# A change to a kernel

A Trainium2 kernel in raw Bass. Each change is traced through the code before it is run; then its result is given, and at the end why.

## The inputs

From the reference program:

~~~python
D_MODEL = 2048
BATCH = 1
SEQ = 256
DEPTH = 1
MEM_LEN = 256
EPS = 1e-6
POOL_WINDOWS = (2, 4, 8, 16)
POOL_GROUP_DIM = D_MODEL // 8
POOL_DIM = POOL_GROUP_DIM * len(POOL_WINDOWS)
HGRN_DK = 128
HGRN_DV = 128
HGRN_HEADS = D_MODEL // 256
HGRN_DIM = HGRN_HEADS * HGRN_DK
MIX_DIM = POOL_DIM + HGRN_DIM
IN_DIM = POOL_DIM + 4 * HGRN_DIM
CHUNK = 64
XATTN_HEADS = 4
XATTN_HEAD_DIM = D_MODEL // XATTN_HEADS
N_GROUPS = 4
EXPERTS_PER_GROUP = 4
N_EXPERTS = N_GROUPS * EXPERTS_PER_GROUP
TOP_K_INNER = 2
D_EXPERT = D_MODEL // 4
DEPTH_2 = 2
GRID_W = 64
D_MIX = D_MODEL
N_MIXERS = 4
D_GROUP = D_MIX // N_MIXERS
HEAD_DIM = 64
N_NA_HEADS = D_GROUP // HEAD_DIM
N_RET_HEADS = D_GROUP // HEAD_DIM
N_FFT_GROUPS = 4
FFT_GROUP_DIM = D_GROUP // N_FFT_GROUPS
NA_KH_MAX = 8
NA_KW = 16
RET_CHUNK = 128
CONV_WIDTH = 31
ROPE_BASE = 10000.0
N_IN_PIECES = 13
D_IN = N_IN_PIECES * D_GROUP
_drawn_inputs = setup_inputs
def setup_inputs(seed=0):
    out = dict(first_inputs(seed))
    for name, value in second_inputs(seed + 1).items():
        if name != "x":
            out[name + "_2"] = value
    return out
def setup_inputs(seed=0):
    import zlib
    import numpy as np
    out = dict(_drawn_inputs(seed))
    spreads = {}
    factors = {'norm_mix': 2.734,
     'pool_scale': 3.293,
     'hgrn_norm': 3.107,
     'norm_xattn': 4.638,
     'norm_mem': 8.0,
     'norm_ffn': 3.586,
     'norm_g_2': 8.0,
     'b_ada_2': 6.231,
     'na_rel_bias_2': 8.0,
     'conv_b_2': 8.0,
     'conv_ln_g_2': 8.0,
     'conv_ln_b_2': 8.0,
     'final_g_2': 5.522}
    for name, (base, spread) in spreads.items():
        noise = np.random.default_rng([zlib.crc32(name.encode()), seed]).standard_normal(out[name].shape)
        drawn = base * np.exp(spread * noise) if base else spread * noise
        out[name] = __import__('jax').numpy.asarray(drawn.astype(out[name].dtype))
    for name, factor in factors.items():
        out[name] = (out[name] * factor).astype(out[name].dtype)
    return out
~~~

## The kernel

This version passes the check below. Parts that the changes do not touch are left out, as marked.

~~~python
from contextlib import ExitStack
import numpy as np
import concourse.bass as bass
from concourse import mybir
F32 = mybir.dt.float32
F16 = mybir.dt.float16
I32 = mybir.dt.int32
ALU = mybir.AluOpType
ACT = mybir.ActivationFunctionType
AX = mybir.AxisListType
P = 128
T = 256
TT = T // P
D = 2048
KC = D // P
EPS = 1e-6
W_SCALE = 256.0
BLK = 2048
RAW = 4
ROOMS = RAW + 4
SPL = 2
# ... lines 22 to 29 left out
X_DH = D // X_HEADS
GROUPS, PER_GROUP = 4, 4
N_EXP = GROUPS * PER_GROUP
D_EXP = 512
TILES = 4
SLOT = P // 2
SPARE = 3
# ... lines 37 to 39 left out
GATE_UP = 2 * PER_GROUP * 8
MOE_STEPS = GATE_UP + 4 * PER_GROUP * 2
LAYERS = 2
PIECES = 13
Z_ORDER = [10, 11, 2, 3, 4, 6, 7, 8, 0, 5, 12, 1, 9]
# ... lines 45 to 52 left out
DH = 64
FOLD, MIRROR = P // 2, T // 2 + 1
NEG = -1.0e30
def constants():
# ... lines 57 to 65 left out
    half = DH // 2
# ... lines 67 to 82 left out
    out["spare"] = np.tile(np.repeat(np.arange(SPARE), GROUPS - 1), (P, 1))
# ... lines 84 to 99 left out
    for name, n, split in STREAM:
# ... lines 101 to 108 left out
def raw_rooms():
    (first, _, n), total = places()["moe"], sum(n for _, n, _ in STREAM)
    rooms, uses, last = [], [0] * ROOMS, [-1] * ROOMS
# ... lines 112 to 122 left out
def ada_plan():
    at, count = {}, [0]
# ... lines 125 to 137 left out
    for ph in ("wq", "wv"):
# ... lines 139 to 151 left out
    for ph, steps in ada_plan().items():
# ... lines 153 to 159 left out
    for name, n, split in STREAM:
# ... lines 161 to 165 left out
def build(nc, A, table, const_at, columns, router, out):
    ctx = ExitStack()
    with ctx:
        def sb(name, shape, dt=F32):
            return ctx.enter_context(nc.sbuf_tensor(name, shape, dt))
        sems = {}
        def S(name):
            if name not in sems:
                sems[name] = ctx.enter_context(nc.semaphore(name))
            return sems[name]
        raw_full = [S(f"raw_full{j}") for j in range(ROOMS)]
        raw_taken = [S(f"raw_taken{j}") for j in range(ROOMS)]
        rooms = raw_rooms()
        hi_done = S("hi_done")
        block_done = [S(f"block_done{j}") for j in range(SPL)]
# ... lines 181 to 185 left out
        w_hi = sb("w_hi", [P, SPL, BLK], F16)
        w_lo = sb("w_lo", [P, SPL, BLK], F16)
        XT = sb("XT", [P, KC, T])
        H = sb("H", [P, 2 * BLK])
        xh = H[:, 0:BLK].bitcast(F16).rearrange("p (c t) -> p c t", t=T)
        xl = H[:, BLK:2 * BLK].bitcast(F16).rearrange("p (c t) -> p c t", t=T)
        Z = sb("Z", [P, 52, T])
        Y = sb("Y", [P, KC, T])
# ... lines 194 to 198 left out
        SM = sb("SM", [P, 64])
# ... lines 200 to 218 left out
        raw_at = [raw[:, r, :] for r in range(RAW)] + [w3, Yf[:, 0:BLK], Yf[:, BLK:2 * BLK], Zf[:, 40 * T:48 * T]]
# ... lines 220 to 227 left out
        eps = sb("eps", [P, 1])
        one_h = sb("one_h", [P, 1], F16)
        ada_hi = sb("ada_hi", [P, ADA_N], F16)
        NS = sb("NS", [P, 3, T])
        ssum, nstd, rstd = NS[:, 0, :], NS[:, 1, :], NS[:, 2, :]
        RW = sb("RW", [P, KC, GROUPS + N_EXP])
        RT = sb("RT", [P, 224])
        OWNER = sb("OWNER", [P, SPARE], I32)
        PT = sb("PT", [P, TILES + 1, T], F16)
        MOD = sb("MOD", [P, LAYERS, 3 * KC])
        GAIN = sb("GAIN", [P, KC])
        LG = sb("LG", [P, 96])
        NAS = sb("NAS", [P, 32])
# ... lines 241 to 255 left out
        GB = ctx.enter_context(nc.psum_tensor("GB", [P, 4, 512], F32))
        MB = ctx.enter_context(nc.psum_tensor("MB", [P, 4, 512], F32))
        MM_AT = {"ga": 0, "pt": KC, "tr": KC + 4, "un": KC + 4 + 4 * TILES}
# ... lines 259 to 265 stand in the diff
        def turned_at(k):
            return slice(k * P, min(k * P + P, ROWS_SORTED))
# ... lines 268 to 281 left out
        def const(name, rows=P):
            at, n = const_at[name]
# ... lines 284 to 289 left out
        def col(name, i=0, n=1):
            return PC[:, row_at[name] + i:row_at[name] + i + n]
        def chunks(ap):
            return ap.rearrange("p (c t) -> p c t", t=T)
        at = places()
        uses = bank_uses()
        Zn = Z[:, 32:48, :]
# ... lines 297 to 299 left out
        INV = 1.0 / W_SCALE
# ... lines 301 to 330 left out
        def where(ph, j):
            b, s, _ = at[ph]
            if ph in ("z0", "z1"):
                return b + j + (j > FFT_AFTER) + (j > PW_AFTER), s + j
            if ph == "w_in":
                return b + j + (j > POOL_AFTER), s + j
            return b + j, s + j
# ... lines 338 to 342 left out
        K_MAJOR = ("w_in", "w_out", "z0", "z1")
        def piece_end(ph, i, u):
            return 2 + u if i == 0 and ph in K_MAJOR else 4 * i + 2 * u + 1
        def done(eng, ph, j, i=0):
            s = where(ph, j)[1]
            eng.wait_ge(block_done[s % SPL], s // SPL + 1 + 2 * i)
# ... lines 349 to 365 left out
        SQ, SQG = Z[:, 16:32, :], Z[:, 32:48, :]
        block = ctx.enter_context(nc.Block())
        @block.sync
        def _(sp):
# ... lines 370 to 433 left out
            for l in range(LAYERS):
                def small_weights(m):
                    if m == FFT_AFTER:
                        load(f"fft{l}", 0, A["w_fft_2"][l])
                        if l:
                            sp.wait_ge(S("small_mm"), 1)
                        sp.dma_start(NYQ[:, :], A["w_nyq"][l]).then_inc(S("small_in"), 16)
                    if m == PW_AFTER:
                        load(f"pw{l}", 0, A["conv_w_pw_2"][l])
# ... lines 443 to 452 stand in the diff
            gp.memset(eps[:, :], EPS).then_inc(S("fills"), 1)
            gp.memset(one_h[:, :], 1.0).then_inc(S("fills"), 1)
            gp.wait_ge(S("fills"), 3)
            gp.wait_ge(S("sq"), 4)
            gp.dma_start(RW[:, :, :].rearrange("p c n -> p (c n)"), router).then_inc(S("router_in"), 16)
            for k, name in enumerate(("ret_logit_fwd_2", "ret_logit_bwd_2")):
                gp.dma_start(LG[:, 16 * k:16 * k + 16], A[name].rearrange("a b -> (a b)").partition_broadcast(P)).then_inc(S("logits_in"), 16)
            gp.wait_ge(ada_mm, 1)
            gp.memset(w3, 0.0).then_inc(S("bd_zeros"), 1)
# ... lines 462 to 466 left out
            def trailing(k, c, e):
                src, dst = (u if k == 0 else sums_at[(k - 1) % 2]), sums_at[k % 2]
# ... lines 469 to 472 left out
            def pooled(g):
# ... lines 474 to 479 left out
                gp.tensor_tensor(Y[:, 2 * g:2 * g + 2, :], tr, u[:, 2 * g:2 * g + 2, :], ALU.subtract).then_inc(S("pooled"), 1)
# ... lines 481 to 492 left out
            pooled(3)
            gp.wait_ge(S("mix_lo"), 4)
            gp.dma_start(Yf, A["mem"]).then_inc(S("mem_in"), 16)
            gp.wait_ge(ada_used[1], 7 * ADA_STEPS // 2)
            gp.dma_start(slot_index, A["slot_index"]).then_inc(S("index_in"), 16)
# ... lines 498 to 505 stand in the diff
                act.wait_ge(raw_full[r], 16 * n)
                if ph == "moe":
                    act.wait_ge(block_done[s % SPL], s // SPL - 1)
                    if j < 2:
                        act.wait_ge(S("x_o"), 2 * X_HEADS)
                    w = ring_hi[j // 2 % 2][:, j % 2 * BLK:j % 2 * BLK + BLK]
                else:
                    act.wait_ge(block_done[s % SPL], s // SPL + 2 * i)
                    w = w_hi[:, s % SPL, :]
                act.activation(w, raw_at[r], ACT.Copy, scale=W_SCALE).then_inc(hi_done, 1)
                if (ph, j) in parts_due:
                    ada_high(parts_due[ph, j])
            def ada_high(u):
# ... lines 519 to 522 left out
                act.activation(ada_hi[:, :], ada_sums(u), ACT.Copy).then_inc(S("ada_hi"), 1)
            def root(n):
                act.wait_ge(S("norm_var"), n)
                act.activation(nstd, ssum, ACT.Sqrt).then_inc(S("norm_std"), 1)
# ... lines 527 to 544 stand in the diff
            for g in range(4):
                act.wait_ge(S(f"x_in{g}"), 16)
                act.activation(Zn[:, 4 * g:4 * g + 4, :], XT[:, 4 * g:4 * g + 4, :], ACT.Square).then_inc(S("sq"), 1)
            token_root(1)
            split("w_in", 0)
            normed_hi(0, Zn, "w_in")
            act.wait_ge(S("small_in"), 16)
            act.activation(SM[:, 24:40], col("c_2", 0, 16), ACT.Silu).then_inc(S("c_silu"), 1)
            F = Z[:, 16:24, :].rearrange("p h t -> p (h t)")
# ... lines 554 to 685 left out
            def evict_to(ph, i, u):
                done(act, ph, 4 * i + 2 * u + 1)
                hi, src = x_part(ph, i, u, 0)
                act.activation(hi, src, ACT.Copy, scale=INV).then_inc(S("ev_hi"), 1)
            def x_exps(h):
                act.wait_ge(S("x_max"), h + 1)
                for a in range(TT):
                    act.activation(x_p[:, h, a, :], MB[:, h % 2, a * T:a * T + T], ACT.Exp, bias=NAS[:, 4 * h + a:4 * h + a + 1],
                                   scale=X_DH ** -0.5, accum_out=NAS[:, 4 * h + 2 + a:4 * h + 3 + a]).then_inc(S("x_exp"), 1)
# ... lines 695 to 771 left out
            def rows_hi(q):
                act.wait_ge(S("p_rows"), 2 * q + 2)
                for a in range(TT):
                    act.activation(h_rows_hi[:, a, 512 * q:512 * q + 512], raw_rows[:, a, 512 * q:512 * q + 512], ACT.Copy,
                                   scale=r_inv[:, a:a + 1]).then_inc(S("rows_hi"), 1)
# ... lines 777 to 806 left out
            def silu(j, k):
                if j:
                    act.wait_ge(S("moe_mm"), MM_AT["tr"] + 4 * (j - 1) + k + 1)
                act.activation(HID[:, k, 0:width(k)], gate_bank(j, k), ACT.Silu, scale=INV).then_inc(S("g_ev"), 1)
            def turned_hi(j, k):
                if j == 3 and k == 0:
                    given_up(act, 5)
                act.wait_ge(S("moe_mm"), MM_AT["tr"] + 4 * j + k + 1)
                act.activation(hid_t[2 * j][:, :, turned_at(k)], turned_bank(j, k).rearrange("p (c n) -> p c n", c=4), ACT.Copy).then_inc(S("moe_hi"), 1)
# ... lines 816 to 821 stand in the diff
            gather_hi(0)
            gather_hi(1)
            for n in range(MOE_STEPS):
# ... lines 825 to 831 stand in the diff
                    if n == 7 and part == 0:
                        place_turned()
                    if n < GATE_UP:
                        if ending and f % 2 == 0:
                            for k in range(TILES):
# ... lines 837 to 853 left out
                    if n in (MOE_STEPS - 11, MOE_STEPS - 2) and part == 1:
# ... lines 855 to 858 left out
                        act.activation(SQ[:, c:e, :], XT[:, c:e, :], ACT.Square).then_inc(S("sq"), 1)
                    if n in (MOE_STEPS - 10, MOE_STEPS - 2) and part == 1:
                        for c in range(8) if n < MOE_STEPS - 2 else range(8, 12):
                            ins = gained_square(c)
                        ins.then_inc(S("sq"), 1)
                    if n + 2 < MOE_STEPS:
                        split("moe", 2 * n + 4 + part)
            split("z0", 0)
# ... lines 867 to 877 stand in the diff
                    n = Z_ORDER[i]
                    if n in (4, 8):
                        if l and n == 4 and u == 0:
                            act.wait_ge(ada_mm, 10)
                        act.activation((nv, rv)[n // 8][:, :, u * T:u * T + T], GB[:, u, :].rearrange("p (a n) -> p a n", a=TT),
                                       ACT.Copy, scale=INV).then_inc(bank_free[u], 1)
                        return
                    f = ACT.Sigmoid if n == 11 else ACT.Silu if n in (1, 5, 9, 12) else ACT.Copy
                    act.activation(Z[:, 4 * n + 2 * u:4 * n + 2 * u + 2, :], GB[:, u, :].rearrange("p (c t) -> p c t", t=T),
                                   f, scale=INV).then_inc(bank_free[u], 1)
# ... lines 888 to 893 left out
                def na_scale(c):
                    for h in (2 * c, 2 * c + 1):
                        act.wait_ge(S("na_p"), 8 * l + h + 1)
                        for a in range(TT):
                            act.activation(na_p(h)[:, a, :], na_p(h)[:, a, :], ACT.Copy,
                                           scale=NAS[:, 4 * (h % 4) + 2 + a:4 * (h % 4) + 3 + a]).then_inc(S("na_scaled"), 1)
# ... lines 900 to 916 left out
                def fft_channels(a):
                    for b in range(2):
                        act.wait_ge(S("fft_mm"), 6 * l + 2 * a + b + 1)
                        src = MB[:, 2 + b, 0:2 * MIRROR].rearrange("p (g n) -> p g n", n=MIRROR)
# ... lines 921 to 946 left out
                def ret_root():
                    act.wait_ge(S("ret_ms"), l + 1)
                    act.activation(Z[:, 24:28, :], MB[:, 0:2, :].rearrange("p b (a k) -> p (b a) k", k=T), ACT.Ln, bias=eps[:, :],
                                   scale=1.0 / DH).then_inc(S("ret_std"), 1)
# ... lines 951 to 1010 left out
                if l:
# ... lines 1012 to 1021 stand in the diff
            def link(ins, wait=True):
# ... lines 1023 to 1026 left out
            def ada_step(n):
# ... lines 1028 to 1038 left out
                dve.scalar_tensor_tensor(sums, w, SM[:, 24 + k:25 + k], sums, ALU.mult, ALU.add).then_inc(ada_used[n % 2], 1)
            def ada_add(u):
                dve.wait_ge(ada_mm, u + 1)
                mod = MOD[:, u // 6, u % 6 * 8:u % 6 * 8 + 8]
                if u % 6 < 4:
                    dve.tensor_tensor(mod, ada_bank(u), col("b_ada_2", 8 * u, 8), ALU.add).then_inc(ada_mod, 1)
                    return
                link(dve.tensor_tensor(mod, ada_bank(u), col("b_ada_2", 8 * u, 8), ALU.add))
# ... lines 1047 to 1055 stand in the diff
                r = rooms[b][0]
                dve.scalar_tensor_tensor(lo, raw_at[r], W_SCALE, hi, ALU.mult, ALU.subtract).then_inc(raw_taken[r], 1)
                if ph == "moe":
                    return
                m = j + 4 * i
                if ph == "z0" and 4 <= m < 12:
                    final_norm(2 * m - 8)
                    final_norm(2 * m - 7)
                if m > 2 or ph not in K_MAJOR:
                    modulation(ph, m)
# ... lines 1066 to 1094 left out
            def pair_add(ph, p):
                dve.wait_ge(S("sq"), SQ_AT[ph] + p + 1)
                if p > 1:
                    dve.wait_ge(S("sq_add"), ADD_AT[ph] + p - 1)
                dve.tensor_tensor(pair_sq[0], pair_sq[0], pair_sq[1], ALU.add).then_inc(S("sq_add"), 1)
            def spread_root(r):
# ... lines 1101 to 1130 stand in the diff
                    ins = dve.scalar_tensor_tensor(dst[:, c, :], src[:, c, :], gain(c), rstd, ALU.mult, ALU.mult)
                ins.then_inc(S(ready), 1)
            for g in range(1, 3):
                dve.wait_ge(S("sq"), g + 1)
                link(dve.tensor_tensor(Zn[:, 0:4, :], Zn[:, 0:4, :], Zn[:, 4 * g:4 * g + 4, :], ALU.add))
            dve.tensor_tensor(Zn[:, 0:2, :], Zn[:, 0:2, :], Zn[:, 2:4, :], ALU.add).then_inc(S("sq_add"), 1)
            dve.wait_ge(S("sq"), 4)
            link(dve.tensor_tensor(Zn[:, 12:14, :], Zn[:, 12:14, :], Zn[:, 14:16, :], ALU.add))
            dve.tensor_tensor(Zn[:, 12, :], Zn[:, 12, :], Zn[:, 13, :], ALU.add).then_inc(S("sq_add"), 1)
# ... lines 1140 to 1146 stand in the diff
            Q = Z[:, 8:16, :].rearrange("p h t -> p (h t)")
            EO = Z[:, 48:52, :].rearrange("p h t -> p (h t)").rearrange("p (g s) -> p g s", s=HALF)
            Y1 = Y[:, 8:16, :].rearrange("p h t -> p (h t)")
# ... lines 1150 to 1161 left out
            def running(k):
                if k == 0:
                    dve.wait_ge(S("log_f"), 1)
                src, dst = (by_chunk(w) for w in ((F, w1), (w1, F))[k % 2])
# ... lines 1166 to 1351 left out
                dve.tensor_tensor(dst[:, 4 * g:4 * g + 4, :], src[:, 4 * g:4 * g + 4, :], hi[:, 4 * g:4 * g + 4, :], ALU.subtract).then_inc(S("norm_lo"), 1)
# ... lines 1353 to 1475 left out
            mx, shift, ssm, pg, eq, gsel = v2(40, 1), v2(48, 4), v2(56, 1), v2(58, 1), v2(60, 4), v2(68, 4)
# ... lines 1477 to 1480 left out
            taken_by, owner, base = RT[:, 192:201], RT[:, 201:204], v2(204, 1)
# ... lines 1482 to 1522 left out
            spare = const("spare").rearrange("p (j g) -> p j g", j=SPARE)
# ... lines 1524 to 1526 left out
            def groups_left():
                dve.tensor_tensor(shift, lgg, spread(mx, 4), ALU.subtract).then_inc(S("r_exp_in"), 1)
                for g in range(GROUPS):
                    part = lg[:, :, GROUPS + 4 * g:GROUPS + 4 * g + 4]
# ... lines 1531 to 1553 left out
                dve.tensor_copy(xs_lo[:, c, :], gather_bank(c, 1)).then_inc(S("moe_lo"), 1)
            def weigh():
                dve.wait_ge(S("moe_mm"), MM_AT["pt"] + 4)
                dve.tensor_scalar(weight, MB[:, 0, 0:4 * TILES], INV, None, ALU.mult).then_inc(S("moe_lo"), 1)
# ... lines 1558 to 1563 left out
            def turned_lo(j, k):
                dve.wait_ge(S("moe_hi"), HI_AT["t"] + 4 * j + k + 1)
                at_ = turned_at(k)
                dve.tensor_tensor(hid_t[2 * j + 1][:, :, at_], turned_bank(j, k).rearrange("p (c n) -> p c n", c=4), hid_t[2 * j][:, :, at_],
                                  ALU.subtract).then_inc(S("moe_lo"), 1)
            def out_lo(q, k):
# ... lines 1570 to 1576 stand in the diff
            gather_lo(1)
            rows_lo(1)
            split("moe", 2)
            split("moe", 3)
            rows_lo(2)
            rows_lo(3)
            for n in range(MOE_STEPS):
# ... lines 1584 to 1590 stand in the diff
                    if n == 7 and part == 1:
                        weigh()
                    if n < GATE_UP:
                        if ending and f % 2:
                            for k in range(TILES):
# ... lines 1596 to 1613 left out
                    if n == 6 and part == 1:
                        dve.wait_ge(ada_mod, 6)
                        link(dve.scalar_tensor_tensor(GAIN[:, :], MOD[:, 0, KC:2 * KC], 1.0, col("norm_g_2", 0, KC), ALU.add, ALU.mult))
                        link(dve.tensor_tensor(GAIN[:, :], GAIN[:, :], col("norm_final", 0, KC), ALU.mult))
                    if n == MOE_STEPS - 6 and part == 1:
# ... lines 1619 to 1637 stand in the diff
            link(dve.tensor_scalar(v, v4, EPS, None, ALU.mult))
            link(dve.scalar_tensor_tensor(v, GB[:, 0, 2:4], 1.0 / D, v, ALU.mult, ALU.add))
            dve.sem_inc(S("norm_var"), 1)
# ... lines 1641 to 1647 stand in the diff
                    dve.wait_ge(S("norm_r"), 3)
                ins = dve.scalar_tensor_tensor(XT[:, c, :], XT[:, c, :], col("norm_final", c), r_first, ALU.mult, ALU.mult)
                if c == KC - 1:
# ... lines 1651 to 1657 stand in the diff
                def gated_input():
                    evicted(dve, l, 1)
# ... lines 1660 to 1838 left out
                if l == 0:
                    split("z1", 0)
                pair_add(mix, 6)
                evict_gated(3, 1)
                if l:
# ... lines 1844 to 1856 stand in the diff
                s = at[ph][1] + j
                hi = w_hi[:, s % SPL, :].rearrange("p (c n) -> p c n", c=8)
                lo = w_lo[:, s % SPL, :].rearrange("p (c n) -> p c n", c=8)
                first = start
                groups = groups or [(range(8), None)]
                for ks, wait in groups:
# ... lines 1863 to 1866 left out
                    for n in range(2):
                        o = GB[:, b, n * T:n * T + T]
                        half = slice(n * P, n * P + P)
# ... lines 1870 to 1876 left out
            def block(ph, m, x=(xh, xl), ready=None, rows=False, between=None, late=(0, 1, 2, 3)):
                s = where(ph, m)[1]
                taken(pe, ph, m)
                u, k = (m % 2, m // 2) if m < 4 and ph in K_MAJOR else (m % 4 // 2, m % 2)
                if k == 0:
                    pe.wait_ge(bank_free[u], uses[ph][u] + m // 4)
                groups = None
# ... lines 1884 to 1890 stand in the diff
            def spare(n, o):
                for _ in range(n):
                    pe.matmul(o, ones[:, :], ones[:, :], start=True, stop=True, skip_group_check=True)
# ... lines 1894 to 1904 left out
            def token_sum(o, sq, first, last):
                for a in range(TT):
                    ins = pe.matmul(o[:, a:a + 1], sq[:, a * P:a * P + P], ones[:, 0:1], start=first and a == 0, stop=last, skip_group_check=True)
                return ins
            def spread_root(n, o):
                pe.wait_ge(S("norm_diag"), n)
                pe.matmul(o, ones[:, :], r_diag, start=True, stop=True).then_inc(S("norm_r"), 1)
# ... lines 1912 to 2169 left out
            def turn_hid(j, k):
# ... lines 2171 to 2173 left out
                ins.then_inc(S("moe_mm"), 1)
            def unsort(q, b):
                pe.wait_ge(S("moe_lo"), LO_AT["y"] + 4 * q + 4)
                for n in range(2):
                    for k in range(TILES):
                        d, turned = ((2 * b + n) * P, k) if k < 3 else (b * P, 3 + n)
                        for y in (y_hi, y_lo):
# ... lines 2181 to 2196 stand in the diff
                if n < GATE_UP:
                    j = f // 2
# ... lines 2199 to 2201 left out
                    elif j == 0:
                        if k == 0:
                            pe.wait_ge(S("moe_lo"), LO_AT["weight"] + 1)
# ... lines 2205 to 2226 left out
            for n in range(MOE_STEPS):
                f, kh = n // 8, n % 8
                hi, lo = (r[n % 2].rearrange("p (c g n) -> p c g n", g=GROUPS, c=2) for r in (ring_hi, ring_lo))
                if n < GATE_UP:
                    o_bank, j = (up_bank if f % 2 else gate_bank), f // 2
                    x_hi, x_lo, c0 = xs_hi, xs_lo, 2 * kh
                else:
                    o_bank, j, e = out_bank, f - 8, kh // 2
                    x_hi, x_lo, c0 = hid_t[2 * e], hid_t[2 * e + 1], kh % 2 * 2
                for c in range(2):
# ... lines 2237 to 2242 left out
                    for k in range(TILES):
                        if kh == 0 and c == 0:
                            bank_ready(n, k)
                        for x, w, part in ((x_hi, hi, 0), (x_hi, lo, 1), (x_lo, hi, 2)):
                            for h in range(2):
# ... lines 2248 to 2253 left out
                                ins = pe.matmul(o_bank(j, k)[r:r + SLOT], x[:, c0 + c, at_:at_ + SLOT], v,
                                                start=kh == 0 and c == 0 and part == 0, stop=kh == 7 and c == 1 and part == 2, skip_group_check=True)
# ... lines 2256 to 2261 stand in the diff
                            turn_places()
                        if n >= 17 and n % 16 == 1 and n < GATE_UP + 3 and k % 2 == 0:
                            turn_hid(n // 16 - 1, 2 * c + k // 2)
# ... lines 2265 to 2276 stand in the diff
            for l in range(LAYERS):
                ph = f"z{l}"
# ... lines 2279 to 2374 left out
                def fft_map():
# ... lines 2376 to 2380 left out
                    for n in range(4):
                        even, odd = (banks[:, n // 2, n % 2 * MIRROR:n % 2 * MIRROR + MIRROR] for banks in (MB[:, 2:4, :], GB[:, 2:4, :]))
                        cut = slice(n * P, n * P + P)
# ... lines 2384 to 2413 left out
                for m in range(4 * PIECES):
# ... lines 2415 to 2445 left out
                    if m == 47:
                        pe.wait_ge(S("ret_o"), 4 * l + 4)
                        pe.wait_ge(S("conv_s"), l + 1)
# ... lines 2449 to 2455 stand in the diff
                    block(f"mix{l}", m, W2, ("mix_lo", 7 + 5 * l, 5 + 5 * l, 9 + 5 * l, 6 + 5 * l), late=(1, 0, 3, 2))
                pair_sum(f"mix{l}", 0)
                pair_sum(f"mix{l}", 1).then_inc(S("norm_ms"), 1)
                spare(5, GB[:, 3, 0:P])
# ... lines 2460 to 2465 stand in the diff
          "w_in_2", "w_fft_2", "na_rel_bias_2", "ret_logit_fwd_2", "ret_logit_bwd_2", "conv_w_2", "conv_b_2",
          "conv_ln_g_2", "conv_ln_b_2", "conv_w_pw_2", "w_out_2", "final_g_2"]
def blocks_of(w):
    lead, n = w.shape[:-2], w.shape[-1] // T
    return np.moveaxis(w.reshape(*lead, 2, 8, P, n, T), -2, -5).swapaxes(-3, -2).reshape(*lead, n, 2, P, BLK)
# ... lines 2471 to 2509 left out
def lay_out(inputs, nc):
    tables = constants()
    arrays, A, const_at, at = {}, {}, {}, 0
# ... lines 2513 to 2515 left out
    for name in given:
        arrays[name] = np.ascontiguousarray(laid_out(name, given[name]))
        A[name] = nc.dram_tensor(name, arrays[name].shape, F32, kind="ExternalInput").ap()
    arrays["w_nyq"] = np.ascontiguousarray(given["w_fft_2"][:, FOLD::P])
    A["w_nyq"] = nc.dram_tensor("w_nyq", arrays["w_nyq"].shape, F32, kind="ExternalInput").ap()
# ... lines 2521 to 2526 left out
    A["slot_index"] = nc.dram_tensor("slot_index", arrays["slot_index"].shape, F32, kind="ExternalInput").ap()
# ... lines 2528 to 2541 left out
~~~

## The check

Each version is built for the chip and then run in the instruction-level simulator with its race detector on. The run must end, and the outputs must be finite and agree with the reference within bounds. A version can fail by a data race, a semaphore race, a deadlock, NaN or inf, wrong values, a read of memory that it has not written, or a refusal by the build. The simulator fills memory that was never written with NaN and refuses most reads of bytes that still belong to an earlier tile.

## Change 1, to the kernel above

~~~diff
--- before.py
+++ after.py
@@ -259,7 +259,8 @@
         HI_AT = {"ga": 0, "pt": KC, "t": KC + 3, "y": KC + 3 + 4 * TILES}
         LO_AT = {"ga": 0, "weight": KC, "t": KC + 1, "y": KC + 1 + 4 * TILES}
         SQ_AT = {"x": 0, "wo": 4, "two": 12, "mix0": 18, "mix1": 26}
-        ADD_AT = {"x": 0, "wo": 2, "two": 8, "mix0": 12, "mix1": 18}
+        ADD_AT = {"x": 0, "wo": 2, "two": 8, "mix0": 11, "mix1": 17}
+        UNITS = [(0,), (1,)] + [(2 * q, 2 * q + 1) for q in range(1, 8)]
         r_all, r_first, r_diag = MB[:, 1, 0:T], MB[:, 2, 0:T], NS[:, 0, :]
         def width(k):
             return D_EXP if k < 3 else HALF_EXP
@@ -443,10 +444,17 @@
                 linear(f"z{l}", Z_ORDER, small_weights)
                 linear(f"mix{l}")
             load_due(0)
-            for g in range(4):
-                sp.wait_ge(S("norm_out"), g + 1)
-                sp.dma_start(out[g], Zn[:, 4 * g:4 * g + 4, :].rearrange("p c t -> p (c t)")).then_inc(S("stored"), 16)
-            sp.wait_ge(S("stored"), 64)
+            def store(g, c, n):
+                sp.dma_start(out[g, :, c * T:(c + n) * T], Zn[:, 4 * g + c:4 * g + c + n, :].rearrange("p c t -> p (c t)")).then_inc(S("stored"), 16)
+            for g in (1, 2):
+                sp.wait_ge(S("norm_out"), g)
+                store(g, 0, 4)
+            sp.wait_ge(S("pooled"), 5)
+            store(0, 0, 4)
+            for k in range(2):
+                sp.wait_ge(S("norm_out"), 3 + k)
+                store(3, 2 * k, 2)
+            sp.wait_ge(S("stored"), 80)
         @block.gpsimd
         def _(gp):
             gp.memset(ones[:, :], 1.0).then_inc(S("fills"), 1)
@@ -498,8 +506,18 @@
             for l in range(LAYERS):
                 gp.wait_ge(S("un_add"), 8) if l == 0 else gp.wait_ge(S("norm_ms"), 5)
                 gp.dma_start(W[:, 0:2 * BLK], A["na_rel_bias_2"][l]).then_inc(S("bias_in"), 16)
+            gp.wait_ge(S("final_x"), 8)
+            gp.tensor_tensor(Zn[:, 0:4, :], XT[:, 0:4, :], nstd[:, None, :].broadcast_to([P, 4, T]), ALU.mult).then_inc(S("pooled"), 1)
         @block.scalar
         def _(act):
+            def split_half(ph, j, half):
+                b, s = where(ph, j)
+                r, n = rooms[b]
+                if half == 0:
+                    act.wait_ge(raw_full[r], 16 * n)
+                    act.wait_ge(block_done[s % SPL], s // SPL)
+                cut = slice(half * BLK // 2, half * BLK // 2 + BLK // 2)
+                act.activation(w_hi[:, s % SPL, cut], raw_at[r][:, cut], ACT.Copy, scale=W_SCALE).then_inc(hi_done, 1)
             def split(ph, j, i=0):
                 b, s = where(ph, j)
                 r, n = rooms[b]
@@ -527,18 +545,21 @@
             def token_root(n, var=r_var, root_at=r_root):
                 act.wait_ge(S("norm_var"), n)
                 act.activation(root_at, var, ACT.Sqrt).then_inc(S("norm_std"), 1)
-            def normed_hi(base, src, ph, shift=None):
+            def normed_hi(base, src, ph):
                 for q in range(8):
                     act.wait_ge(S("norm_h"), base + q + 1)
-                    if shift is None:
-                        ins = act.activation(xh[:, 2 * q:2 * q + 2, :], src[:, 2 * q:2 * q + 2, :], ACT.Copy)
-                    else:
-                        for c in (2 * q, 2 * q + 1):
-                            ins = act.activation(xh[:, c, :], src[:, c, :], ACT.Identity, bias=shift(c))
-                    ins.then_inc(S("norm_hi"), 1)
-                    if q == 2 and ph == "w_in":
+                    act.activation(xh[:, 2 * q:2 * q + 2, :], src[:, 2 * q:2 * q + 2, :], ACT.Copy).then_inc(S("norm_hi"), 1)
+                    if q == 2:
                         split(ph, 1)
                     if q == 5:
+                        split(ph, 2)
+            def shifted_hi(base, src, ph, shift):
+                for n, unit in enumerate(UNITS):
+                    act.wait_ge(S("norm_h"), base + n + 1)
+                    for c in unit:
+                        ins = act.activation(xh[:, c, :], src[:, c, :], ACT.Identity, bias=shift(c))
+                    ins.then_inc(S("norm_hi"), 1)
+                    if n == 6:
                         split(ph, 2)
             act.wait_ge(S("fills"), 3)
             act.activation(SM[:, 40:41], eps[:, :], ACT.Sqrt)
@@ -816,6 +837,11 @@
             def out_hi(q, k):
                 if q:
                     act.wait_ge(S("moe_mm"), MM_AT["un"] + 2 * q)
+                if q == 3:
+                    if k < 3:
+                        act.wait_ge(S("moe_mm"), MM_AT["un"] + 2 * q + k + 1)
+                    else:
+                        done(act, "moe", 2 * MOE_STEPS - 1)
                 act.activation(y_hi[:, k, 0:width(k)], out_bank(q, k), ACT.Copy, scale=INV).then_inc(S("moe_hi"), 1)
             def gained_square(c):
                 return act.activation(SQG[:, c, :], XT[:, c, :], ACT.Square, scale=col("norm_final", c))
@@ -825,7 +851,7 @@
                 f, last = n // 8, n % 8 == 7
                 for part in range(2):
                     ending = last and part == 1
-                    if ending:
+                    if ending and n < MOE_STEPS - 1:
                         done(act, "moe", 2 * n + 1)
                     if n < 7:
                         gather_hi(2 * n + 2 + part)
@@ -867,11 +893,13 @@
             split("z0", 1)
             for b in range(2):
                 act.wait_ge(S("un_add"), 7 + b)
+                if b == 0:
+                    act.activation(SQ[:, 12:14, :], XT[:, 12:14, :], ACT.Square)
                 gained_square(12 + 2 * b)
                 gained_square(13 + 2 * b).then_inc(S("sq"), 1)
             token_root(4, two_var, two_root)
             for l in range(LAYERS):
-                normed_hi(16 + 8 * l, Y, f"z{l}", shift=lambda c: MOD[:, l, c:c + 1])
+                shifted_hi(16 + 9 * l, Y, f"z{l}", lambda c: MOD[:, l, c:c + 1])
                 ph = f"z{l}"
                 def evict(i, u):
                     done(act, ph, piece_end(ph, i, u))
@@ -1012,10 +1040,14 @@
                     final_gained(6)
                 else:
                     split("z1", 0)
+                    act.activation(SM[:, 40:41], eps[:, :], ACT.Sqrt)
+                    split_half("z1", 1, 0)
                 pair_squares(7, mix)
                 if l == 0:
-                    split("z1", 1)
+                    split_half("z1", 1, 1)
                 token_root(5 + l)
+            act.wait_ge(S("norm_r"), 6)
+            act.activation(nstd, MB[:, 3, 0:T], ACT.Copy).then_inc(S("final_x"), 1)
         @block.vector
         def _(dve):
             steps = [0]
@@ -1047,9 +1079,16 @@
                 dve.tensor_scalar(mod, mod, INV, None, ALU.mult).then_inc(ada_mod, 1)
             adds = {("w_in", 22): 0, ("wk", 10): 1, ("wq", 9): 2, ("wv", 3): 3, ("wv", 13): 4, ("wo", 8): 5,
                     ("z0", 20): 7, ("z0", 33): 8, ("mix0", 14): 9, ("z1", 20): 10, ("z1", 33): 11}
+            def split_half(ph, j, half):
+                b, s = where(ph, j)
+                dve.wait_ge(hi_done, s + 1 + half)
+                cut = slice(half * BLK // 2, half * BLK // 2 + BLK // 2)
+                ins = dve.scalar_tensor_tensor(w_lo[:, s % SPL, cut], raw_at[rooms[b][0]][:, cut], W_SCALE, w_hi[:, s % SPL, cut], ALU.mult, ALU.subtract)
+                if half:
+                    ins.then_inc(raw_taken[rooms[b][0]], 1)
             def split(ph, j, i=0):
                 b, s = where(ph, j)
-                dve.wait_ge(hi_done, s + 1 + 4 * i)
+                dve.wait_ge(hi_done, s + 1 + 4 * i + (s > at["z1"][1]))
                 hi, lo = w_hi[:, s % SPL, :], w_lo[:, s % SPL, :]
                 if ph == "moe":
                     hi, lo = (r[j // 2 % 2][:, j % 2 * BLK:j % 2 * BLK + BLK] for r in (ring_hi, ring_lo))
@@ -1101,30 +1140,35 @@
                 for a in range(TT):
                     ins = dve.tensor_scalar(r_diag[:, a * P:a * P + P], ident, r[:, a:a + 1], None, ALU.mult)
                 ins.then_inc(S("norm_diag"), 1)
-            def normed(q, src, gain, dst):
-                for c in (2 * q, 2 * q + 1):
+            def normed(unit, src, gain, dst):
+                for c in unit:
                     ins = dve.scalar_tensor_tensor(dst[:, c, :], src[:, c, :], gain(c), r_all, ALU.mult, ALU.mult)
                 ins.then_inc(S("norm_h"), 1)
-            def normed_lo(base, q, src, shift):
-                dve.wait_ge(S("norm_hi"), base + q + 1)
-                if shift is None:
-                    ins = dve.tensor_tensor(xl[:, 2 * q:2 * q + 2, :], src[:, 2 * q:2 * q + 2, :], xh[:, 2 * q:2 * q + 2, :], ALU.subtract)
-                else:
-                    for c in (2 * q, 2 * q + 1):
-                        ins = dve.scalar_tensor_tensor(xl[:, c, :], src[:, c, :], shift(c), xh[:, c, :], ALU.add, ALU.subtract)
-                ins.then_inc(S("norm_lo"), 1)
-            def normed_parts(n, base, src, gain, dst, ph, shift=None):
-                split(ph, 0 if ph == "w_in" else 1)
+            def normed_parts(n, src, gain, dst):
+                split("w_in", 0)
                 dve.wait_ge(S("small_in"), 16)
                 dve.wait_ge(S("norm_r"), n)
-                normed(0, src, gain, dst)
+                normed((0, 1), src, gain, dst)
                 for q in range(8):
                     if q < 7:
-                        normed(q + 1, src, gain, dst)
-                    normed_lo(base, q, dst, shift)
-                    if q == 3 and ph == "w_in":
-                        split(ph, 1)
+                        normed((2 * q + 2, 2 * q + 3), src, gain, dst)
+                    dve.wait_ge(S("norm_hi"), q + 1)
+                    dve.tensor_tensor(xl[:, 2 * q:2 * q + 2, :], dst[:, 2 * q:2 * q + 2, :], xh[:, 2 * q:2 * q + 2, :], ALU.subtract).then_inc(S("norm_lo"), 1)
+                    if q == 3:
+                        split("w_in", 1)
                     if q == 5:
+                        split("w_in", 2)
+            def shifted_parts(n, base, src, gain, dst, ph, shift):
+                dve.wait_ge(S("norm_r"), n)
+                normed(UNITS[0], src, gain, dst)
+                for k, unit in enumerate(UNITS):
+                    if k + 1 < len(UNITS):
+                        normed(UNITS[k + 1], src, gain, dst)
+                    dve.wait_ge(S("norm_hi"), base + k + 1)
+                    for c in unit:
+                        ins = dve.scalar_tensor_tensor(xl[:, c, :], dst[:, c, :], shift(c), xh[:, c, :], ALU.add, ALU.subtract)
+                    ins.then_inc(S("norm_lo"), 1)
+                    if k == 6:
                         split(ph, 2)
             def apply(n, g, src, gain, dst=Zn, ready="norm_h"):
                 for c in range(4 * g, 4 * g + 4):
@@ -1140,7 +1184,7 @@
             token_root(1)
             dve.wait_ge(S("ident_in"), 16)
             spread_root(r_inv)
-            normed_parts(1, 0, XT, lambda c: col("norm_mix", c), Zn, "w_in")
+            normed_parts(1, XT, lambda c: col("norm_mix", c), Zn)
             dve.tensor_tensor(SM[:, 0:8], col("hgrn_lb_logits", 0, 8), col("hgrn_lb_logits", 8, 8), ALU.subtract).then_inc(S("lb_diff"), 1)
             Fh = Z[:, 16:24, :]
             F = Fh.rearrange("p h t -> p (h t)")
@@ -1570,7 +1614,7 @@
                 dve.wait_ge(S("moe_hi"), HI_AT["y"] + 4 * q + k + 1)
                 dve.scalar_tensor_tensor(y_lo[:, k, 0:width(k)], out_bank(q, k), INV, y_hi[:, k, 0:width(k)], ALU.mult, ALU.subtract).then_inc(S("moe_lo"), 1)
             def unsort_add(q, b):
-                dve.wait_ge(S("moe_mm"), MM_AT["un"] + 2 * q + b + 1)
+                dve.wait_ge(S("moe_mm"), MM_AT["un"] + 2 * q + b + 1 + (TILES - 1) * (q == 3))
                 c = 4 * q + 2 * b
                 dve.tensor_tensor(XT[:, c:c + 2, :], XT[:, c:c + 2, :], unsorted_bank(q, b).rearrange("p (c t) -> p c t", t=T), ALU.add).then_inc(S("un_add"), 1)
             gather_lo(0)
@@ -1584,7 +1628,7 @@
                 f, last = n // 8, n % 8 == 7
                 for part in range(2):
                     ending = last and part == 1
-                    if ending:
+                    if ending and n < MOE_STEPS - 1:
                         done(dve, "moe", 2 * n + 1)
                     if n < 7:
                         gather_lo(2 * n + 2 + part)
@@ -1619,19 +1663,19 @@
                         for k, sq in enumerate((SQ, SQG)):
                             dve.wait_ge(S("sq"), SQ_AT["two"] + k + 1)
                             link(dve.tensor_tensor(sq[:, 0:4, :], sq[:, 0:4, :], sq[:, 4:8, :], ALU.add))
-                    if n == MOE_STEPS - 1 and part == 0:
-                        for k, sq in enumerate((SQ, SQG)):
+                    if n == MOE_STEPS - 1:
+                        for k, sq in ((part, (SQ, SQG)[part]),):
                             dve.wait_ge(S("sq"), SQ_AT["two"] + k + 3)
                             link(dve.tensor_tensor(sq[:, 0:4, :], sq[:, 0:4, :], sq[:, 8:12, :], ALU.add))
                             dve.tensor_tensor(sq[:, 0:2, :], sq[:, 0:2, :], sq[:, 2:4, :], ALU.add).then_inc(S("sq_add"), 1)
                     if n + 2 < MOE_STEPS:
                         split("moe", 2 * n + 4 + part)
+            unsort_add(3, 0)
             split("z0", 0)
-            for b in range(2):
-                unsort_add(3, b)
-                dve.wait_ge(S("un_add"), 7 + b)
-                c = 12 + 2 * b
-                dve.tensor_tensor(SQ[:, c:c + 2, :], XT[:, c:c + 2, :], XT[:, c:c + 2, :], ALU.mult).then_inc(S("sq_add"), 1)
+            unsort_add(3, 1)
+            dve.wait_ge(S("un_add"), 8)
+            dve.tensor_tensor(SQ[:, 14:16, :], XT[:, 14:16, :], XT[:, 14:16, :], ALU.mult).then_inc(S("sq_add"), 1)
+            split("z0", 1)
             dve.wait_ge(S("norm_ms"), 4)
             v4, v = two_var[:, 0:2], two_var[:, 2:4]
             link(dve.tensor_scalar(v4, GB[:, 0, 0:2], 1.0 / D, EPS, ALU.mult, ALU.add))
@@ -1641,7 +1685,7 @@
             dve.wait_ge(S("norm_std"), 4)
             inverse_root(two_inv, two_root, two_var)
             spread_root(two_inv[:, 2:4])
-            normed_parts(2, 16, XT, lambda c: GAIN[:, c:c + 1], Y, "z0", shift=lambda c: MOD[:, 0, c:c + 1])
+            shifted_parts(2, 16, XT, lambda c: GAIN[:, c:c + 1], Y, "z0", lambda c: MOD[:, 0, c:c + 1])
             spread_root(two_inv[:, 0:2])
             def final_norm(c):
                 if c == 0:
@@ -1651,7 +1695,7 @@
                     link(ins)
             for l in range(LAYERS):
                 if l:
-                    normed_parts(4, 24, XT, lambda c: GAIN[:, c:c + 1], Y, "z1", shift=lambda c: MOD[:, 1, c:c + 1])
+                    shifted_parts(4, 25, XT, lambda c: GAIN[:, c:c + 1], Y, "z1", lambda c: MOD[:, 1, c:c + 1])
                 ph = f"z{l}"
                 n_taps = 4 * TAPS * l
                 tapped = [0]
@@ -1844,13 +1888,16 @@
                     dve.wait_ge(S("sq"), SQ_AT["mix1"] + 8)
                     for c in (14, 15):
                         link(dve.tensor_scalar(XT[:, c, :], XT[:, c, :], col("final_g_2", c), None, ALU.mult))
+                else:
+                    split_half("z1", 1, 0)
                 token_root(5 + l)
                 spread_root(r_inv)
+                if l == 0:
+                    split_half("z1", 1, 1)
             dve.wait_ge(S("final_x"), 7)
             dve.wait_ge(S("norm_r"), 5)
-            for g in range(4):
-                dve.tensor_tensor(Zn[:, 4 * g:4 * g + 4, :], XT[:, 4 * g:4 * g + 4, :], r_all[:, None, :].broadcast_to([P, 4, T]),
-                                  ALU.mult).then_inc(S("norm_out"), 1)
+            for c, n in ((4, 4), (8, 4), (12, 2), (14, 2)):
+                dve.tensor_tensor(Zn[:, c:c + n, :], XT[:, c:c + n, :], r_all[:, None, :].broadcast_to([P, n, T]), ALU.mult).then_inc(S("norm_out"), 1)
         @block.tensor
         def _(pe):
             def product(ph, j, b, k0, start, stop, groups=None, x=(xh, xl), rows=False, between=None):
@@ -1884,7 +1931,10 @@
                 if ready and m < 4 and m % 4 // 2 == 0 and ph not in K_MAJOR:
                     order = [g for g in late if g // 2 == k]
                     groups = [(range(4 * g % 8, 4 * g % 8 + 4), (S(ready[0]), ready[1 + g])) for g in order]
-                if m in (0, 2) and ph in K_MAJOR:
+                if m in (0, 2) and ph in ("z0", "z1"):
+                    units = [(n, u) for n, u in enumerate(UNITS) if u[0] // 8 == k]
+                    groups = [(range(u[0] % 8, u[-1] % 8 + 1), (S(ready[0]), ready[1 + n])) for n, u in units]
+                elif m in (0, 2) and ph in K_MAJOR:
                     n = len(ready) // 2
                     groups = [(range(8 * g // n % 8, 8 * g // n % 8 + 8 // n), (S(ready[0]), ready[1 + g])) for g in range(n * k, n * k + n)]
                 product(ph, m, u, 8 * k, k == 0, k == 1, groups, x, rows, between).then_inc(block_done[s % SPL], 1)
@@ -2181,16 +2231,18 @@
                             ins = pe.matmul(unsorted_bank(q, b)[:, n * T:n * T + T], y[:, k, d:d + P], PT[:, turned, :],
                                             start=n == 0 and k == 0 and y is y_hi, stop=k == TILES - 1 and y is y_lo, skip_group_check=True)
                 ins.then_inc(S("moe_mm"), 1)
-            def two_sums(c0, c1, n):
-                if c0 == 0:
-                    pe.wait_ge(S("moe_lo"), LO_AT["y"] + 12)
-                else:
-                    pe.wait_ge(S("sq"), SQ_AT["two"] + n + 2)
-                pe.wait_ge(S("sq_add"), ADD_AT["two"] + n)
-                for c in range(c0, c1):
-                    token_sum(GB[:, 0, 0:2], SQ[:, c, :], c == 0, c == KC - 1)
+            def first_sums(k, sq):
+                pe.wait_ge(S("moe_lo"), LO_AT["y"] + 12)
+                pe.wait_ge(S("sq_add"), ADD_AT["two"] + k + 1)
+                for c in range(2):
+                    token_sum(GB[:, 0, 2 * k:2 * k + 2], sq[:, c, :], k == c == 0, False)
+            def two_sums(b):
+                pe.wait_ge(S("sq"), SQ_AT["two"] + 5 + b)
+                pe.wait_ge(S("sq_add"), ADD_AT["two"] + 2 + b)
+                for c in (12 + 2 * b, 13 + 2 * b):
+                    token_sum(GB[:, 0, 0:2], SQ[:, c, :], False, c == KC - 1)
                     ins = token_sum(GB[:, 0, 2:4], SQG[:, c, :], False, c == KC - 1)
-                if c1 == KC:
+                if b:
                     ins.then_inc(S("norm_ms"), 1)
             def bank_ready(n, k):
                 f = n // 8
@@ -2256,6 +2308,8 @@
                         if k == TILES - 1:
                             s = at["moe"][1] + 2 * n + c
                             ins.then_inc(block_done[s % SPL], 1)
+                        elif n == MOE_STEPS - 1 and c == 1:
+                            ins.then_inc(S("moe_mm"), 1)
                         if n < 7 and k == 0:
                             gather(2 * n + 2 + c)
                         if n == 7 and c == 0 and k == 0:
@@ -2265,12 +2319,13 @@
                         if n >= GATE_UP + 8 and kh == 1 and k == 2:
                             unsort(f - 9, c)
             pe.wait_ge(S("un_add"), 6)
-            spare(4, GB[:, 3, 0:P])
-            two_sums(0, 2, 2)
+            first_sums(0, SQ)
+            spare(3, GB[:, 3, 0:P])
             unsort(3, 0)
             unsort(3, 1)
-            two_sums(12, 14, 3)
-            two_sums(14, 16, 4)
+            first_sums(1, SQG)
+            two_sums(0)
+            two_sums(1)
             spare(5, GB[:, 3, 0:P])
             spread_root(2, r_all)
             spare(8, GB[:, 3, 0:P])
@@ -2449,7 +2504,7 @@
                         pe.wait_ge(S("var_read"), TT + l + 1)
                         pe.wait_ge(S("ret_std"), 2 * l + 1)
                         small(f"pw{l}", ca, MB[:, 0:2, :])
-                    block(ph, m, ready=("norm_lo", *range(17 + 8 * l, 25 + 8 * l)), rows=Z_ORDER[m // 4] in (4, 8))
+                    block(ph, m, ready=("norm_lo", *range(17 + 9 * l, 26 + 9 * l)), rows=Z_ORDER[m // 4] in (4, 8))
                 for m in range(16):
                     if l == 0 and m == 13:
                         ada_columns(9)
@@ -2460,6 +2515,8 @@
                 spread_root(4 + l, r_all)
                 if l == 0:
                     spare(8, GB[:, 3, 0:P])
+                else:
+                    spread_root(5, MB[:, 3, 0:T])
 INPUTS = ["x", "mem", "norm_mix", "w_in", "pool_w", "pool_scale", "hgrn_lb_logits", "hgrn_norm", "w_out",
           "norm_xattn", "norm_mem", "xattn_wq", "xattn_wk", "xattn_wv", "xattn_wo", "norm_ffn", "router_group",
           "router_expert", "w_gate", "w_up", "w_down", "norm_final", "c_2", "norm_g_2", "w_ada_2", "b_ada_2",
~~~

### Trace

1. Hunks in order:
- `ADD_AT` mix0/mix1 become 11/17; `UNITS` is added (9 units over 16 chunks).
- SP: five output stores on `norm_out`, `pooled`, `stored`.
- Pool: writes `Zn[:, 0:4]` from XT and `nstd`, increments `pooled`.
- ACT: `split_half`; `normed_hi` is cut into `normed_hi` and `shifted_hi`; `out_hi` gets waits for q=3; the last `done` is dropped; ACT squares chunks 12:14; z1 block 1 is split in halves; `nstd` is copied from MB bank 3.
- DVE: `split_half`; one is added to the `hi_done` wait; `shifted_parts`; `unsort_add` target; SQ/SQG sums by part; z0 splits moved; final multiply over chunks 4 to 15.
- PE: groups for z0/z1; `first_sums`/`two_sums` in GB bank 0; three more `moe_mm`; `norm_lo` targets; a second `spread_root(5, ...)` into MB bank 3.

2. `sq_add`. "two" starts at 8. DVE adds 9 (SQ, last n, part 0), 10 (SQG, part 1), 11 (chunks 14:16). So mix0 starts at 11. The step from mix0 to mix1 was 18-12=6 and is now 17-11=6. `first_sums(0)` waits 9, `first_sums(1)` 10, `two_sums(0)` 10, `two_sums(1)` 11. All four match.

3. `sq`. "two" starts at 12; four increments in the MOE loop give 16, and the b loop gives 17 and 18. `two_sums(b)` waits 12+5+b, which is 17 and 18, and mix0 starts at 18. ACT writes `SQ[:, 12:14]` without an increment, but `gained_square(13)` follows on the same queue and carries one. ScalarE's queue is strict FIFO in the Trainium skill's PSUM page, and the passing code already lets the second `gained_square` signal for the first. Is XT 12:14 final there? ACT waits `un_add` 7, the add of q=3, b=0. The simultaneous b=1 add touches XT 14:16 only.

4. GB bank 0. `first_sums(0, SQ)` has `start=k == c == 0`, true only for k=0, c=0, and `token_sum` limits it to a=0. It clears the bank's bits; columns 0 and 1 are written by k=0. For k=1, columns 2:4 have clear bits, so the first write overwrites and later ones add, as the Trainium skill's PSUM page gives for a matmul without the first flag. Could `unsort(3, b)` between them clear this bank? The old code also issued it between the partial sums at columns 0:4 and their continuation, so that bank is not shared with `unsorted_bank(3, b)`. DVE reads after `norm_ms` 4, signalled by `two_sums(1)`.

5. `moe_mm`. `unsort(2, c)` ends the count at un+6. In the last n, c=1, tiles k=0,1,2 give un+7, +8, +9. `out_hi(3, k)` waits un+6+k+1, the same 7, 8, 9; k=3 uses `done` on the last block. `unsort(3, 0)` gives un+10 and `unsort(3, 1)` un+11; `unsort_add` waits un+6+b+1+3, giving 10 and 11. Each signal sits on a tile's last matmul (part 2, last h). Does early eviction meet PE in the same bank? Tiles k<3 are 512 fp32 wide, a full 2 KiB bank, so tile k+1 lies in another bank. The 256-wide last tile cannot fit with any of them. The definition of `out_bank` is left out.

6. The removed `done(dve, ...)`. DVE's `out_lo(3, k)` still waits `moe_hi` y+12+k+1, after ACT's read of that tile; ACT itself waited un+6, after PE's last read of the previous `y_lo`. The order is still carried.

7. z0 splits. ACT runs z0 0, z0 1, then the squares. DVE runs `unsort_add(3,0)`, z0 0, `unsort_add(3,1)`, the square, z0 1. Apart from their loads, ACT's splits need only MOE blocks completed, and PE completes them without the z0 parts. No cycle forms.

8. `hi_done` across z1. Let S be z1's start. Block 0 gives S+1. The halves of block 1 (s=S+1) give S+2 and S+3; DVE waits s+1+half, the same pair. Block 2 gives S+4; DVE waits S+2+1+(S+2>S)=S+4. Would a call with i>0 and j=0 miss the added one? `raw_full[r]` is chosen from j alone and `evict` passes full indices such as `4 * i + 2 * u + 1`, so the z blocks carry their number in j. The calls themselves are left out. `raw_taken` rises once, after half 1, in DVE order.

9. Slot reuse for z1 block 1. Its slot was used by block S-1, mix0's m=15. ACT waits `block_done[s % SPL]` in half 0. PE's block 15 does not need `pair_squares(7)`, so ACT waiting before those squares cannot close a cycle. DVE's half 0 comes before `token_root(5)`, its half 1 after `spread_root`; ACT finishes both halves before its own `token_root`. The warm-up rewrites `SM[:, 40:41]`; later users of that column, if any, are left out.

10. Units. `UNITS` is (0),(1),(2,3)...(14,15). `norm_h` and `norm_hi` bases are 16 and 25, nine apart. PE targets are `range(17, 26)` and `range(26, 35)`. For m=0, k=0: units 0 to 4, ranges 0:1, 1:2, 2:4, 4:6, 6:8, waits 17 to 21. For m=2: units 5 to 8, local ranges 0:2 to 6:8, waits 22 to 25. `w_in` keeps 8//2=4 groups per half.

11. Does the split of block 2 at unit 6 deadlock? ACT waits for PE block 0, which needs `norm_lo` of units 0 to 4. DVE needs `norm_hi` only through unit 4, already issued. DVE stops at k=6 for that split after unit 6's low part. ACT then proceeds to unit 7, whose `norm_h` DVE had issued before low part 6.

12. The tail. PE issues `spread_root(5, r_all)`, making `norm_r` 5, then the same diagonal into MB bank 3, making 6. Are old readers of bank 3 finished? `norm_diag` 5 follows DVE's last work and ACT's `norm_std`, so both precede. ACT copies bank 3 while DVE reads bank 1, separate banks. ACT's copy makes `final_x` 8, after its earlier seven; DVE's wait for 7 stays satisfied by the same ordered increments.

13. Pool reads XT 0:4 and `nstd`, all SBUF, after `final_x` 8, and writes Z 32:36. Earlier users of Z precede PE's second spread. GpSimd has no PSUM operand here, which is why ACT's copy exists. Four `pooled(g)` calls give 4, so 5 names this write. DVE writes chunks 4:8, 8:12, 12:14, 14:16; SP waits 1, 2, then 3 and 4 for the halves of group 3. Stored is 5*16=80.

14. Weighing. Every printed count closes and no cycle is found. The riskiest new access is ACT reading `out_bank(3, k)` while PE still fills the next tile; `MM_AT["un"] + 2 * q + k + 1` closes it. What remains is in left-out lines: another `hi_done` or `norm_h` waiter, or a user of SM column 40. The forecast is a pass.

Verdict before the run: it passes the check (chance of passing: 82 in 100).

### Result

The version passed the check.

## Why change 1 passed

A near version failed with a data race:

~~~text
PsumBankConflict: PSUM bank conflict (core 0): Activation READ(MB) and the earlier DVE READ(MB) both use PSUM bank 5, partitions 0-31, and nothing orders them: the earlier instruction is DVE instruction #1660 and engine Activation is only synchronized with DVE instructions through #1656.
Prior Instruction I-7231 : DVE TensorTensor out=[dt.float32@Z_set+11776:[[13312, 128], [1, 512]]] in=[dt.float32@XT_set+3584:[[4096, 128], [1, 512]], dt.float32@MB_set+512:[[2048, 128], [0, 2], [1, 256]]] op=AluOpType.mult  update:S[norm_out]++1
[cut]
~~~

From that version to this one:

~~~diff
--- before.py
+++ after.py
@@ -1047,6 +1047,6 @@
                     split_half("z1", 1, 1)
                 token_root(5 + l)
-            act.wait_ge(S("norm_r"), 5)
-            act.activation(nstd, r_all, ACT.Copy).then_inc(S("final_x"), 1)
+            act.wait_ge(S("norm_r"), 6)
+            act.activation(nstd, MB[:, 3, 0:T], ACT.Copy).then_inc(S("final_x"), 1)
         @block.vector
         def _(dve):
@@ -2516,4 +2516,6 @@
                 if l == 0:
                     spare(8, GB[:, 3, 0:P])
+                else:
+                    spread_root(5, MB[:, 3, 0:T])
 INPUTS = ["x", "mem", "norm_mix", "w_in", "pool_w", "pool_scale", "hgrn_lb_logits", "hgrn_norm", "w_out",
           "norm_xattn", "norm_mem", "xattn_wq", "xattn_wk", "xattn_wv", "xattn_wo", "norm_ffn", "router_group",
~~~

The delicate place is the tail. After `norm_r` reaches 5, DVE runs four multiplies that read `r_all`, which is `MB[:, 1, 0:T]`. Pool needs the same row for its own share but cannot read PSUM, so ACT copies it into `nstd` in SBUF.

In the near version ACT waited on `norm_r` 5 and read `r_all` itself. Both engines were released by the same increment, and no semaphore ordered one read against the other. The message names that pair: Activation READ(MB) and the DVE multiply I-7231 at `MB_set+512`, element 512 being the start of MB bank 1, reported as PSUM bank 5. Its XT offset 3584 is chunk 14, so it is the last of the four multiplies.

The rule is in both the message and the Trainium skill's PSUM page: two engines may not touch one bank and quadrant unordered, reads against reads included.

Here PE repeats the product with `spread_root(5, MB[:, 3, 0:T])`, and ACT waits for `norm_r` 6 and reads `MB[:, 3, 0:T]`. DVE keeps bank 1, ACT has bank 3, and the wait for 6 orders ACT after PE's write. Pool then waits for `final_x` 8 before it reads `nstd`.

The trace in hindsight. The forecast was right. Step 12 decided the case: it gave PE's second product as `norm_r` 6 and set ACT's bank 3 against DVE's bank 1. Step 14 nevertheless ranked the `out_bank(3, k)` eviction as the riskiest access, while the near run failed at the place step 12 had closed. Steps 5, 8, 9 and 12 leaned on left-out lines: the definition of `out_bank`, the split calls, the stream order, and the earlier seven increments of `final_x`. Step 13 did too, for the calls of `pooled` before `pooled(3)`. The pass settles these doubts for the simulator only, the other waiters on `hi_done` and users of SM column 40 included; a chip run is not run.

To carry over. When a change gives a second engine its own read of a PSUM value, check whether one semaphore increment releases both readers; if nothing orders them, they need different banks or quadrants, even though both only read.
